# A change to a kernel

A Trainium2 kernel in raw Bass. Each change is traced through the code before it is run; then its result is given, and at the end why.

## The inputs

From the reference program:

~~~python
D_MODEL = 1024
BATCH = 1
SEQ = 512
DEPTH = 2
DEC_BATCH = 8
DEC_SEQ = 8
PAST_LEN = 4096
PAGE_SIZE = 128
H_RET = 4
DK_RET = D_MODEL // 8
DV_RET = D_MODEL // 4
D_RET_QK = H_RET * DK_RET
D_RET_V = H_RET * DV_RET
RET_CHUNK = 128
ROPE_BASE = 10000.0
D_LRU = D_MODEL
N_LRU_BLOCKS = 8
LRU_BLOCK = D_LRU // N_LRU_BLOCKS
CONV_W = 4
RG_C = 8.0
D_FF = 4 * D_MODEL
NORM_EPS = 1e-6
GN_EPS = 1e-5
D_IN = 2 * D_RET_QK + 2 * D_RET_V + 2 * D_LRU + 2 * D_MODEL
kernel_name = 'hybrid_retention_rglru_adaln_step'
_drawn_inputs = setup_inputs
def setup_inputs(seed: int = 0) -> dict:
    key = jax.random.key(seed)
    ks = jax.random.split(key, 32)
    f32 = jnp.float32
    def nrm(k, shape, scale):
        return jax.random.normal(k, shape, f32) * scale
    u = jax.random.uniform(ks[20], (DEPTH, D_LRU), f32, 0.9, 0.999)
    a0 = u ** (1.0 / RG_C)
    lru_lambda = jnp.log(a0) - jnp.log1p(-a0)
    return {
        'x_prompt': nrm(ks[0], (BATCH, SEQ, D_MODEL), 1.0),
        'x_sample': nrm(ks[1], (DEC_BATCH, DEC_SEQ, D_MODEL), 1.0),
        'c_prompt': nrm(ks[2], (BATCH, D_MODEL), 1.0),
        'c_sample': nrm(ks[3], (DEC_BATCH, D_MODEL), 1.0),
        'state_ret': nrm(ks[4], (DEPTH, DEC_BATCH, H_RET, DK_RET, DV_RET), 0.5),
        'state_lru': nrm(ks[5], (DEPTH, DEC_BATCH, D_LRU), 0.5),
        'state_conv': nrm(ks[6], (DEPTH, DEC_BATCH, CONV_W - 1, D_LRU), 1.0),
        'w_ada': nrm(ks[7], (DEPTH, D_MODEL, 6 * D_MODEL), 0.5 * D_MODEL ** -0.5),
        'b_ada': nrm(ks[8], (DEPTH, 6 * D_MODEL), 0.01),
        'norm1_g': 1.0 + nrm(ks[9], (DEPTH, D_MODEL), 0.02),
        'norm2_g': 1.0 + nrm(ks[10], (DEPTH, D_MODEL), 0.02),
        'w_in': nrm(ks[11], (DEPTH, D_MODEL, D_IN), D_MODEL ** -0.5),
        'w_proj_ret': nrm(ks[12], (DEPTH, D_RET_V, D_MODEL), D_RET_V ** -0.5),
        'w_proj_lru': nrm(ks[13], (DEPTH, D_LRU, D_MODEL), D_LRU ** -0.5),
        'w_out': nrm(ks[14], (DEPTH, D_MODEL, D_MODEL), D_MODEL ** -0.5),
        'conv_w': nrm(ks[15], (DEPTH, CONV_W, D_LRU), CONV_W ** -0.5),
        'conv_b': nrm(ks[16], (DEPTH, D_LRU), 0.01),
        'w_rg_a': nrm(ks[17], (DEPTH, N_LRU_BLOCKS, LRU_BLOCK, LRU_BLOCK), LRU_BLOCK ** -0.5),
        'b_rg_a': nrm(ks[18], (DEPTH, D_LRU), 0.01),
        'w_rg_x': nrm(ks[19], (DEPTH, N_LRU_BLOCKS, LRU_BLOCK, LRU_BLOCK), LRU_BLOCK ** -0.5),
        'b_rg_x': nrm(ks[21], (DEPTH, D_LRU), 0.01),
        'lru_lambda': lru_lambda,
        'w_mlp1': nrm(ks[22], (DEPTH, D_MODEL, D_FF), D_MODEL ** -0.5),
        'w_mlp2': nrm(ks[23], (DEPTH, D_FF, D_MODEL), D_FF ** -0.5),
        'final_g': 1.0 + nrm(ks[24], (D_MODEL,), 0.02),
    }
def setup_inputs(seed=0):
    import zlib
    import numpy as np
    out = dict(_drawn_inputs(seed))
    spreads = {}
    factors = {'norm2_g': 4.523, 'b_rg_a': 38.392, 'b_rg_x': 8.0, 'final_g': 8.224}
    for name, (base, spread) in spreads.items():
        noise = np.random.default_rng([zlib.crc32(name.encode()), seed]).standard_normal(out[name].shape)
        drawn = base * np.exp(spread * noise) if base else spread * noise
        out[name] = __import__('jax').numpy.asarray(drawn.astype(out[name].dtype))
    for name, factor in factors.items():
        out[name] = (out[name] * factor).astype(out[name].dtype)
    return out
~~~

## The kernel

This version passes the check below. Parts that the changes do not touch are left out, as marked.

~~~python
from contextlib import ExitStack
import numpy as np
import concourse.bass as bass
from concourse import mybir
F32 = mybir.dt.float32
F32R = mybir.dt.float32r
ALU = mybir.AluOpType
ACT = mybir.ActivationFunctionType
DM, SEQ, DEPTH, DB, DS, PAST = 1024, 512, 2, 8, 8, 4096
HEADS, DK, DV, CHUNK = 4, 128, 256, 128
NORM_EPS, GN_EPS, DEC_W = 1e-6, 1e-5, 4
KT = DM // 128
HALF_P, HALF_S = SEQ // 2, DB * DS // 2
HALF = HALF_P + HALF_S
TOK = 2 * HALF
GROUPS = 1 + DB
ADA_COLS = 6 * DM
# ... lines 18 to 23 stand in the diff
QUARTERS = 4
LAYER_TILES = AT_MLP + QUARTERS * 16
STREAM = DEPTH * LAYER_TILES + 4
_off = {}
_n = 0
for _name, _w in (("cos", TOK), ("sin", TOK), ("qdec", HEADS * (CHUNK + DS)), ("mask", HEADS * CHUNK),
                  ("mask_s", HEADS * NB_S), ("kdm", HEADS * DB), ("kdec", HEADS), ("cdec", HEADS),
                  ("cdec_s", HEADS), ("ident", 128), ("mean", 128)):
# ... lines 32 to 35 left out
class Chain:
    def __init__(self, eng, sem, base):
        self.eng, self.sem, self.base, self.n = eng, sem, base, 0
    def link(self, ins, carry=None):
        self.n += 1
        ins.then_inc(self.sem, 1)
        self.eng.wait_ge(self.sem, self.base + self.n)
        if carry is not None:
            carry(self.eng)
def one(buf, m):
    return buf[:, bass.ds(m, 1), :].rearrange("p o (a b) -> p (o a) b", a=2)
def prompt(tile):
    return tile[:, :, 0:HALF_P]
def sample(tile):
    return tile[:, :, HALF_P:HALF]
def build(nc, stream, ada_in, x_in, c_in, small_in, fg_in, h0_in, conv_in, wrg_in, state_in, const_in,
          y_out, ret_p_out, lru_out, conv_out, ret_s_out):
    ctx = ExitStack()
    with ctx:
        at = [(nc.sbuf_base + 31) // 32 * 32]
        def place(name, shape, dt=F32, offset=None):
            size = int(np.prod(shape[1:])) * 4
            if offset is None:
                offset = at[0]
                at[0] += (size + 31) // 32 * 32
                assert at[0] <= nc.sbuf_usable_end, (name, at[0])
            t = nc.alloc_sbuf_tensor_at(name, shape, dt, offset=offset)
            offs[name] = offset
            return t
# ... lines 65 to 74 left out
        qk = place("qk", [128, KT, TOK])
        o_t = place("o_t", [128, KT, TOK], F32, offs["b_hi"])
        tmp = place("tmp", [128, 8, TOK])
        side = place("side", [128, 2, 672])
        v_tok = place("v_tok", [128, SEQ // 128, DM], F32, offs["tmp"])
        v_s = place("v_s", [128, DM], F32, offs["side"])
        lo = offs["b_lo"]
        ada_raw = [place(f"ada_raw{n}", [128, 1024], F32, at_byte) for n, at_byte in
                   enumerate((offs["qk"] + 4 * TOK * 4, offs["qk"] + 4 * TOK * 4 + 4096, offs["side"], lo))]
        ada_row = place("ada_row", [128, 512], F32, lo + 4 * 4096)
        s_p = place("s_p", [128, 2, DV], F32, lo)
        on_p = place("on_p", [128, 2, DV], F32, lo + 2048)
        p_m = place("p_m", [128, 2, CHUNK], F32, lo + 4096)
        kd_p = place("kd_p", [128, 2, DK], F32, lo + 5120)
        k_st = place("k_st", [128, 2, 2, CHUNK], F32, lo + 6144)
        q_st = place("q_st", [128, 2, 2, CHUNK], F32, lo + 8192)
        s_s = place("s_s", [128, 2, DB, DV], F32, lo)
# ... lines 92 to 105 stand in the diff
        ada_sum = place("ada_sum", [128, 2, 4, GROUPS])
        scale1 = place("scale1", [128, KT, GROUPS])
        scale2 = place("scale2", [128, KT, GROUPS])
        c_act = place("c_act", [128, KT * GROUPS])
        sp_pos = place("sp_pos", [128, DEPTH * KT])
        sp_neg = place("sp_neg", [128, DEPTH * KT])
        half_ba = place("half_ba", [128, DEPTH * KT])
        half_bx = place("half_bx", [128, DEPTH * KT])
# ... lines 114 to 130 left out
        acc = [ctx.enter_context(nc.psum_tensor(f"acc{n}", [128, 2, 512], F32)) for n in range(2)]
        misc = ctx.enter_context(nc.psum_tensor("misc", [128, 4, 512], F32))
        def sem(name):
            return ctx.enter_context(nc.semaphore(name))
        raw_loaded = [sem(f"raw_loaded{n}") for n in range(4)]
        h_split, l_split, tile_done, acc_free = sem("h_split"), sem("l_split"), sem("tile_done"), sem("acc_free")
        small_loaded, const_loaded = sem("small_loaded"), sem("const_loaded")
        params_loaded, setup_act, setup_dve = sem("params_loaded"), sem("setup_act"), sem("setup_dve")
        c_loaded = sem("c_loaded")
        ada_loaded = [sem(f"ada_loaded{n}") for n in range(4)]
        ada_used, ada_copied = sem("ada_used"), sem("ada_copied")
        ada_turned, ada_out_ready, ada_ready, scales_ready = sem("ada_turned"), sem("ada_out_ready"), sem("ada_ready"), sem("scales_ready")
        squares_ready, square_chain, mean_ready, std_ready = sem("squares_ready"), sem("square_chain"), sem("mean_ready"), sem("std_ready")
        rstd_ready, xn_ready, xn_chain, h_rounded, h_ready = sem("rstd_ready"), sem("xn_ready"), sem("xn_chain"), sem("h_rounded"), sem("h_ready")
        qk_ready, v_turned, v_ready = sem("qk_ready"), sem("v_turned"), sem("v_ready")
        ma_ready = sem("ma_ready")
        stage_ready, scores_ready, masked_ready = sem("stage_ready"), sem("scores_ready"), sem("masked_ready")
        o_ready, s_ready, mv_ready, gstd_ready, norm_chain = sem("o_ready"), sem("s_ready"), sem("mv_ready"), sem("gstd_ready"), sem("norm_chain")
        on_ready, on_turned, o_t_ready, ret_p_stored = sem("on_ready"), sem("on_turned"), sem("o_t_ready"), sem("ret_p_stored")
        state_loaded, state_stored = [sem(f"state_loaded{n}") for n in range(2)], [sem(f"state_stored{n}") for n in range(2)]
        s_stage_ready, s_scores_ready, s_masked_ready = sem("s_stage_ready"), sem("s_scores_ready"), sem("s_masked_ready")
        s_o_ready, s_update_ready, s_state_ready = sem("s_o_ready"), sem("s_update_ready"), sem("s_state_ready")
        s_mv_ready, s_gstd_ready, s_chain, s_on_ready = sem("s_mv_ready"), sem("s_gstd_ready"), sem("s_chain"), sem("s_on_ready")
        s_turned, s_o_t_ready = sem("s_turned"), sem("s_o_t_ready")
        g_sig, g_gated, g_rounded, o_split = sem("g_sig"), sem("g_gated"), sem("g_rounded"), sem("o_split")
        ret_mixed = sem("ret_mixed")
        conv_chain, conv_kept = sem("conv_chain"), sem("conv_kept")
        wrg_loaded = [sem(f"wrg_loaded{n}") for n in range(2)]
        gates_ready, gates_read, r_ready, a_ready, e_ready, e_root = sem("gates_ready"), sem("gates_read"), sem("r_ready"), sem("a_ready"), sem("e_ready"), sem("e_root")
        lru_chain, cube_chain, cube_ready, gelu_tanh, gelu_ready = (
            sem("lru_chain"), sem("cube_chain"), sem("cube_ready"), sem("gelu_tanh"), sem("gelu_ready"))
        lru_u_ready, scans_done, y_ready, y_rounded = sem("lru_u_ready"), sem("scans_done"), sem("y_ready"), sem("y_rounded")
        mb_sig, m_ready, m_rounded, m_split = sem("mb_sig"), sem("m_ready"), sem("m_rounded"), sem("m_split")
# ... lines 164 to 170 stand in the diff
            "dve": (x_mlp, x_mixed, qk_ready, conv_kept, lru_u_ready, scans_done, y_ready, gelu_ready, s_ready),
            "act": (v_ready, o_t_ready, s_o_t_ready, gates_read, state_stored[0], state_stored[1], ret_p_stored),
            "pe": (o_ready, s_o_ready),
            "pool": (o_split,),
        }
        block = ctx.enter_context(nc.Block())
        @block.sync
        def _(sp):
            def load(t, slot):
                sp.dma_start(raw[:, slot, :], stream[bass.ds(t, 1)].rearrange("o p n -> (o p) n")).then_inc(raw_loaded[slot], 16)
            def load_range(lay, first, count):
                with sp.Fori(0, count // 4) as i:
                    for j in range(4):
                        sp.wait_ge(l_split, lay * LAYER_TILES + i * 4 + (first + j + 1))
                        load(lay * LAYER_TILES + i * 4 + (first + j + 4), j)
            def load_ada(lay, first, groups, left, count):
# ... lines 187 to 189 left out
                for j in range(4):
# ... lines 191 to 193 left out
                    load_tile(lay * (ADA_GROUPS * 4) + (first * 4 + j), j)
                with sp.Fori(0, groups - 1) as i:
                    for j in range(4):
                        load_tile(lay * (ADA_GROUPS * 4) + i * 4 + (first * 4 + j + 4), j)
            with sp.Fori(0, DEPTH) as lay:
                load_ada(lay, 0, ADA_FIRST, x_mlp, lay * 32 + 1)
                load_range(lay, 0, AT_MLP)
                load_ada(lay, ADA_FIRST, ADA_GROUPS - ADA_FIRST, tile_done, lay * LAYER_TILES + AT_MLP)
                load_range(lay, AT_MLP, LAYER_TILES - AT_MLP)
        @block.scalar
        def _(act):
            A = nc.scalar.activation
            for one_more in start_at_1["act"]:
                act.sem_inc(one_more, 1)
# ... lines 208 to 214 stand in the diff
            A(c_sig, c_raw, ACT.Sigmoid).then_inc(setup_act, 1)
            act.wait_ge(small_loaded, 16)
            lam = small[:, :, S_LAM:S_LAM + KT]
            e_abs, e_neg = tmp[:, 3, 0:16].rearrange("p (l k) -> p l k", l=2), tmp[:, 4, 0:16]
            A(e_abs, lam, ACT.Abs).then_inc(setup_act, 1)
            act.wait_ge(setup_act, 2)
            A(e_neg, tmp[:, 3, 0:16], ACT.Exp, scale=-1.0).then_inc(setup_act, 1)
# ... lines 222 to 226 left out
            def split_h(lay, off, i, j):
                act.wait_ge(tile_done, lay * LAYER_TILES + i * 4 + (off + j + 1))
                act.wait_ge(raw_loaded[(j + 2) % 4], lay * (LAYER_TILES * 4) + i * 16 + 16 * (off // 4 + (j + 2) // 4 + 1))
                A(weight_h[:, j % 2, :], raw[:, (j + 2) % 4, :], ACT.Copy).then_inc(h_split, 1)
            def copied(lay, off, i, j):
                act.wait_ge(acc_free, lay * LAYER_TILES + i * 4 + (off + j + 3))
# ... lines 233 to 236 left out
            def ada_row_out(n, g):
                act.wait_ge(ada_used, n * 4 + 8)
                A(ada_row[0:GROUPS, :], misc[0:GROUPS, 2 + g, :], ACT.Copy).then_inc(ada_copied, 1)
            def ada_sum_out(n, g):
                act.wait_ge(ada_turned, n + 1)
                act.wait_ge(ada_ready, n + 1)
                A(ada_sum[:, g], misc[:, 2 + g, 0:384].rearrange("p (q c) -> p q c", q=4)[:, :, 0:GROUPS], ACT.Copy).then_inc(ada_out_ready, 1)
            def ada_groups(lay, first, groups):
                with act.Fori(0, groups // 2) as i:
                    for g in range(2):
                        n = lay * ADA_GROUPS + i * 2 + (first + g)
                        ada_row_out(n, g)
                        ada_sum_out(n, g)
            def norm_std(lay, which):
                act.wait_ge(mean_ready, lay * 2 + which + 1)
                A(qk[:, 2, :].rearrange("p (a b) -> p a b", a=2), misc[:, 0:2, 0:HALF], ACT.Sqrt, bias=eps_n[:]).then_inc(std_ready, 1)
            def norm_tile(lay, which, m, scale, shift_at):
# ... lines 254 to 256 left out
                A(prompt(one(mix, m)), prompt(one(tmp, m)), ACT.Identity, bias=sh, scale=sc)
                A(prompt(one(h_hi, m)), prompt(one(tmp, m)), ACT.Identity, bias=sh, scale=sc)
                A(sample(one(h_hi, m)), sample(one(mix, m)), ACT.Copy).then_inc(h_rounded, 1)
            with act.Fori(0, DEPTH) as lay:
# ... lines 261 to 273 left out
                with act.Fori(0, 2) as i:
                    for j in range(4):
# ... lines 276 to 279 left out
                        A(v_s[0:NB_S, bass.ds(m * 128, 128)], misc[0:NB_S, 1, 0:128], ACT.Copy).then_inc(v_ready, 1)
                def o_evac(i, c, n):
                    act.wait_ge(on_turned, n + 1)
                    dst = o_t[:, bass.ds(i * 4, 4), (c // 2) * HALF + (c % 2) * CHUNK:(c // 2) * HALF + (c % 2) * CHUNK + CHUNK]
                    A(dst, misc[:, 3, :].rearrange("p (c d) -> p c d", c=4), ACT.Copy).then_inc(o_t_ready, 1)
# ... lines 285 to 288 left out
                for t in range(8):
# ... lines 290 to 297 left out
                    copied(lay, AT_MA, zero, t)
                    A(one(mix, zero + t), one(mix, zero + t), ACT.Sigmoid).then_inc(ma_ready, 1)
                    act.wait_ge(mv_ready, n + 1)
                    A(gstd[:], mv[:, :, 1], ACT.Sqrt, bias=eps_g[:]).then_inc(gstd_ready, 1)
# ... lines 302 to 311 left out
                for i in range(2):
                    for j in range(4):
# ... lines 314 to 320 left out
                        A(one(tmp, zero + m), acc[j % 2][:, :, 0:HALF], ACT.Sigmoid).then_inc(g_sig, 1)
                        if j % 2 == 0:
                            act.wait_ge(s_mv_ready, n + 1)
                            A(gstd[0:NB_S, 0:1], mv[0:NB_S, 0, 1:2], ACT.Sqrt, bias=eps_g[0:NB_S]).then_inc(s_gstd_ready, 1)
                        else:
                            act.wait_ge(s_turned, n + 1)
                            for half in range(2):
                                last = A(sample(one(o_t, zero + i * 4 + (2 * e + half))), misc[:, 1, 256 + 64 * half:320 + 64 * half].rearrange("p (a b) -> p a b", a=2), ACT.Copy)
                            last.then_inc(s_o_t_ready, 1)
                            act.wait_ge(s_state_ready, n * 4 + 4)
                            act.dma_start(ret_s_out[bass.ds(lay, 1), :, bass.ds(i * 2 + e, 1)].rearrange("l b h p n -> p (l b h) n"), s_s[:, e]).then_inc(state_stored[e], 16)
                for e in range(2):
                    act.wait_ge(state_stored[e], lay * 32 + 32 + 1)
# ... lines 334 to 339 stand in the diff
                def lru_gates(m, slot):
                    lm = lay * 8 + m
                    col = lambda b: b[:, bass.ds(lm, 1)]
                    t0, t1, t2, t3 = (tmp[:, q, :].rearrange("p (a b) -> p a b", a=2) for q in (4, 5 + slot, 6 - slot, 7))
                    act.wait_ge(lru_u_ready, lm + 1)
                    act.wait_ge(gates_ready, lm + 1)
                    A(t0, misc[:, 0:2, 0:HALF], ACT.Tanh, bias=col(half_ba), scale=0.5)
                    A(t1, misc[:, 2:4, 0:HALF], ACT.Tanh, bias=col(half_bx), scale=0.5).then_inc(gates_read, 1)
# ... lines 348 to 350 left out
                    A(t2, t0, ACT.Tanh, scale=col(sp_pos))
                    A(t3, t0, ACT.Exp, scale=col(sp_neg)).then_inc(a_ready, 1)
                    act.wait_ge(e_ready, lm + 1)
                    A(t0, t0, ACT.Sqrt, scale=0.25).then_inc(e_root, 1)
                def gelu(t):
                    act.wait_ge(cube_ready, lay * 8 + (t + 1))
                    A(side[:, t % 2, 0:TOK], side[:, t % 2, 0:TOK], ACT.Tanh, scale=0.7978845608028654).then_inc(gelu_tanh, 1)
# ... lines 358 to 366 left out
                with act.Fori(0, 2) as i:
                    for j in range(4):
# ... lines 369 to 371 left out
                        A(one(tmp, m), acc[j % 2][:, :, 0:HALF], ACT.Sigmoid).then_inc(mb_sig, 1)
                        A(one(b_hi, m), one(qk, m), ACT.Copy).then_inc(y_rounded, 1)
# ... lines 374 to 377 left out
                act.wait_ge(tile_done, lay * LAYER_TILES + (AT_LRU + 8))
                for m in range(KT):
                    act.wait_ge(m_ready, lay * 8 + m + 1)
                    A(one(b_hi, zero + m), one(mix, zero + m), ACT.Copy).then_inc(m_rounded, 1)
# ... lines 382 to 393 left out
                with act.Fori(0, QUARTERS) as qt:
                    with act.Fori(0, 2) as i:
                        for j in range(4):
# ... lines 397 to 399 left out
                            A(one(b_hi, m), tmp[:, 2 + j % 2, :].rearrange("p (a b) -> p a b", a=2), ACT.Copy).then_inc(u_rounded, 1)
# ... lines 401 to 403 left out
            act.wait_ge(mean_ready, 2 * DEPTH + 1)
            A(qk[:, 2, :].rearrange("p (a b) -> p a b", a=2), misc[:, 0:2, 0:HALF], ACT.Sqrt, bias=eps_n[:]).then_inc(std_ready, 1)
            act.wait_ge(y_ready, DEPTH * 8 + 1)
            act.wait_ge(conv_kept, DEPTH * 8 + 1)
            act.dma_start(lru_out, lru_c[:]).then_inc(stored, 16)
            act.dma_start(conv_out, conv_c[:]).then_inc(stored, 16)
# ... lines 410 to 412 left out
            for j in range(2):
                act.wait_ge(wrg_loaded[j], 16 * (DEPTH * KT // 2 + 1))
# ... lines 415 to 417 left out
        def _(dve):
            V = nc.vector
            dve.sem_inc(acc_free, 2)
            for one_more in start_at_1["dve"]:
                dve.sem_inc(one_more, 1)
# ... lines 423 to 425 left out
            V.tensor_tensor(c_act[:], tmp[:, 0, 0:KT * GROUPS], tmp[:, 1, 0:KT * GROUPS], ALU.mult).then_inc(setup_dve, 1)
# ... lines 427 to 431 left out
            ch = Chain(dve, setup_dve, 1)
# ... lines 433 to 448 left out
            V.memset(qk[:, 0, :], 0.0).then_inc(setup_dve, 1)
            with dve.Fori(0, KT) as m:
                row = x[:, bass.ds(m, 1), :].rearrange("p o n -> p (o n)")
                V.tensor_tensor(qk[:, 1, :], row, row, ALU.mult).then_inc(first_squares, 1)
                dve.wait_ge(first_squares, m * 2 + 1)
                V.tensor_tensor(qk[:, 0, :], qk[:, 0, :], qk[:, 1, :], ALU.add).then_inc(first_squares, 1)
                dve.wait_ge(first_squares, m * 2 + 2)
            dve.sem_inc(squares_ready, 1)
# ... lines 457 to 461 left out
            def split_l(lay, off, i, j):
                dve.wait_ge(h_split, lay * LAYER_TILES + i * 4 + (off + j + 3))
                V.tensor_tensor(weight_l[:, j % 2, :], raw[:, (j + 2) % 4, :], weight_h[:, j % 2, :].bitcast(F32), ALU.subtract).then_inc(l_split, 1)
            def done(lay, off, i, j):
                dve.wait_ge(tile_done, lay * LAYER_TILES + i * 4 + (off + j + 1))
            def copied(lay, off, i, j):
                dve.wait_ge(acc_free, lay * LAYER_TILES + i * 4 + (off + j + 3))
            def norm(lay, which, scale, shift_at):
# ... lines 470 to 476 left out
                def normed(m, base):
                    ch = Chain(dve, xn_chain, base)
# ... lines 479 to 484 left out
                    V.tensor_tensor(hs, xs, sh, ALU.add).then_inc(xn_ready, 1)
                with dve.Fori(0, KT) as m:
                    normed(m, n * 16 + m * 2)
            with dve.Fori(0, DEPTH) as lay:
                dve.wait_ge(x_mlp, lay * 32 + 1)
                carry(dve)
                def gains(scale, seg, g_at):
                    gb = small[:, bass.ds(lay, 1), g_at:g_at + KT].rearrange("p o k -> p (o k)").unsqueeze(2).to_broadcast([128, KT, GROUPS])
                    V.scalar_tensor_tensor(scale[:], ada[:, seg * KT:(seg + 1) * KT, :], 1.0, gb, ALU.add, ALU.mult).then_inc(scales_ready, 1)
# ... lines 494 to 497 left out
                for off, factor in ((AT_Q, 1.0), (AT_K, DK ** -0.5)):
                    for j in range(4):
# ... lines 500 to 507 left out
                        V.scalar_tensor_tensor(t2[64:128], a[0:64], factor, sin[0:64], ALU.mult, ALU.mult).then_inc(acc_free, 1)
                        copied(lay, off, 0, j)
                        V.tensor_tensor(qk[:, off - AT_Q + j, :], o_t[:, c0, :], o_t[:, c0 + 1, :], ALU.add).then_inc(qk_ready, 1)
                with dve.Fori(0, 2) as i:
                    for j in range(4):
                        done(lay, AT_V, i, j)
                        dst = o_t[:, 2 + j % 2, :]
                        V.tensor_copy(dst[:, 0:SEQ].rearrange("p (a b) -> p a b", a=2), prompt(acc[j % 2]))
                        V.tensor_copy(dst[:, SEQ:TOK].rearrange("p (a b) -> p a b", a=2), sample(acc[j % 2])).then_inc(acc_free, 1)
                        split_l(lay, AT_V, i, j)
                with dve.Fori(0, 2) as i:
                    dve.wait_ge(ret_p_stored, lay * 32 + i * 16 + 1)
                    V.memset(s_p[:], 0.0)
                    for c in range(4):
# ... lines 522 to 529 left out
                        V.tensor_copy(one(mix, i * 4 + c), acc[c % 2][:, :, 0:HALF]).then_inc(acc_free, 1)
                        split_l(lay, AT_MA, i, c)
                        dve.wait_ge(o_ready, n + 1 + 1)
                        for e in range(2):
                            last = V.scalar_tensor_tensor(s_p[:, e, :], s_p[:, e, :], cdec[:, bass.ds(i * 2 + e, 1)], misc[:, 2, e * 256:e * 256 + 256], ALU.mult, ALU.add)
                        last.then_inc(s_ready, 1)
                        ch = Chain(dve, norm_chain, n * 2)
                        V.bn_stats(bst[:, 0, :], misc[:, 1, 0:256])
                        ch.link(V.bn_stats(bst[:, 1, :], misc[:, 1, 256:512]), carry)
# ... lines 539 to 541 left out
                        ch.link(V.reciprocal(grs[:], gstd[:]))
# ... lines 543 to 545 left out
                with dve.Fori(0, 2) as i:
                    for j in range(4):
# ... lines 548 to 554 left out
                        kt = misc[0:NB_S, 0, 128:256].unsqueeze(1).to_broadcast([NB_S, DB // 2, DK])
                        km = kdm[:, bass.ds(h, 1), 4 * (j % 2):4 * (j % 2) + 4].rearrange("p o b -> p (o b)").unsqueeze(2).to_broadcast([NB_S, DB // 2, DK])
# ... lines 557 to 559 left out
                        V.tensor_tensor(one(tmp, m), acc[j % 2][:, :, 0:HALF], one(tmp, m), ALU.mult).then_inc(acc_free, 1)
                        ch = Chain(dve, s_chain, n * 2)
                        if j % 2 == 0:
                            dve.wait_ge(s_o_ready, n + 1 + 1)
                            ch.link(V.bn_stats(bst[0:NB_S, 0, :], o), carry)
                            V.bn_aggr(mv[0:NB_S, 0, :], bst[0:NB_S, 0, :]).then_inc(s_mv_ready, 1)
                        for pair in (0, 1) if j % 2 == 0 else (2, 3):
                            dve.wait_ge(s_update_ready, n * 4 + (pair + 1))
                            s = s_s[:, e, 2 * pair:2 * pair + 2, :].rearrange("p b n -> p (b n)")
                            V.scalar_tensor_tensor(s, s, cdec_s[:, bass.ds(h, 1)], misc[:, 2 + pair % 2, :], ALU.mult, ALU.add).then_inc(s_state_ready, 1)
                        if j % 2 == 0:
                            dve.wait_ge(s_gstd_ready, n + 1)
                            ch.link(V.reciprocal(grs[0:NB_S, 0:1], gstd[0:NB_S, 0:1]))
                            V.tensor_scalar(on_s[0:NB_S], o, mv[0:NB_S, 0, 0:1], grs[0:NB_S, 0:1], ALU.subtract, ALU.mult).then_inc(s_on_ready, 1)
# ... lines 574 to 606 stand in the diff
                    t1v = t1.rearrange("p (a b) -> p a b", a=2)
                    dve.wait_ge(gates_read, n + 1 + 1)
                    V.tensor_scalar(t0, t0, 0.5, 0.5, ALU.mult, ALU.add).then_inc(r_ready, 1)
                    V.scalar_tensor_tensor(t1v, t1v, 1.0, one(qk, m), ALU.add, ALU.mult)
                    dve.wait_ge(a_ready, n + 1)
                    Chain(dve, lru_chain, n * 5).link(V.tensor_tensor(t0, t3, t3, ALU.mult))
                    V.scalar_tensor_tensor(t0, t0, 1.0, t2, ALU.add, ALU.mult).then_inc(e_ready, 1)
                def lru_rest(m, slot, gelus, at_slot):
                    n = lay * 8 + m
                    t0, t1, t3 = (tmp[:, q, :] for q in (4, 5 + slot, 7))
                    a, u = (v.rearrange("p (a b) -> p a b", a=2) for v in (t3, t1))
                    h = one(qk, m)
                    ch = Chain(dve, lru_chain, n * 5 + 1)
                    dve.wait_ge(e_root, n + 1)
# ... lines 621 to 627 stand in the diff
                    V.tensor_tensor_scan(h[:, 1, 0:HALF_P], a[:, 1, 0:HALF_P], u[:, 1, 0:HALF_P], h[:, 0, HALF_P - 1:HALF_P], ALU.mult, ALU.add)
                    for q in range(2):
                        last = V.tensor_tensor_scan(h[:, q, HALF_P:HALF], a[:, q, HALF_P:HALF], u[:, q, HALF_P:HALF], 0.0, ALU.mult, ALU.add)
                    ch.link(last)
                    V.tensor_copy(lru_c[:, bass.ds(lay * 8 + m, 1), 0:1].rearrange("p o q -> p (o q)"), h[:, 1, HALF_P - 1:HALF_P])
                    V.tensor_copy(lru_c[:, bass.ds(lay * 8 + m, 1), 1:GROUPS].rearrange("p o (a b) -> p (o a) b", a=2),
                                  sample(h).rearrange("p a (b t) -> p a b t", t=DS)[:, :, :, DS - 1]).then_inc(scans_done, 1)
                    dve.wait_ge(scans_done, n + 1 + 1)
                    dve.wait_ge(gelu_ready, gelus + 1)
                    V.scalar_tensor_tensor(h, one(tmp, at_slot), 0.5, h, ALU.mult, ALU.mult).then_inc(y_ready, 1)
                def gelu(t):
                    dve.wait_ge(gelu_tanh, lay * 8 + (t + 1))
                    V.scalar_tensor_tensor(tmp[:, t % 4, :], side[:, t % 2, 0:TOK], 1.0, tmp[:, t % 4, :], ALU.add, ALU.mult).then_inc(gelu_ready, 1)
# ... lines 641 to 646 left out
                for t in range(16):
                    done(lay, AT_GL, zero, t)
# ... lines 649 to 652 left out
                    if t < 8:
                        dve.wait_ge(y_ready, lay * 8 + (t // 2 + t // 7) + 1)
                        V.tensor_copy(tmp[:, t % 4, :].rearrange("p (a b) -> p a b", a=2), acc[t % 2][:, :, 0:HALF]).then_inc(acc_free, 1)
                    else:
                        dve.wait_ge(ma_ready, lay * 8 + 8)
                        V.tensor_tensor(one(mix, zero + t - 8), acc[t % 2][:, :, 0:HALF], one(mix, zero + t - 8), ALU.mult).then_inc(acc_free, 1)
# ... lines 659 to 663 left out
                with dve.Fori(0, 2) as i:
                    for j in range(4):
# ... lines 666 to 669 left out
                        V.tensor_tensor(one(b_lo, m), one(qk, m), one(b_hi, m).bitcast(F32), ALU.subtract).then_inc(acc_free, 1)
                def merge(i, j):
                    m = i * 4 + j
                    done(lay, AT_LRU, i, j)
                    V.tensor_tensor(one(tmp, m), acc[j % 2][:, :, 0:HALF], one(tmp, m), ALU.mult).then_inc(acc_free, 1)
                    copied(lay, AT_LRU, i, j)
                    V.tensor_tensor(one(mix, m), one(mix, m), one(tmp, m), ALU.add).then_inc(m_ready, 1)
                def split_merged(m):
                    dve.wait_ge(m_rounded, lay * 8 + m + 1)
                    V.tensor_tensor(one(b_lo, zero + m), one(mix, zero + m), one(b_hi, zero + m).bitcast(F32), ALU.subtract).then_inc(m_split, 1)
# ... lines 680 to 691 left out
                def gated_add(j, m, gate_at, base, signal, left):
# ... lines 693 to 698 left out
                    V.tensor_tensor(ts.rearrange("p (a b t) -> p a b t", a=2, t=DS), sample(a).rearrange("p a (b t) -> p a b t", t=DS), gs, ALU.mult).then_inc(acc_free, 1)
                    base()
                    xs = sample(one(x, m))
                    V.tensor_tensor(xs, xs, ts.rearrange("p (a b) -> p a b", a=2), ALU.add).then_inc(signal, 1)
# ... lines 703 to 711 left out
                with dve.Fori(0, QUARTERS) as qt:
                    with dve.Fori(0, 2) as i:
                        for j in range(4):
                            n, m = lay * 32 + qt * 8 + i * 4 + j, i * 4 + j
                            done(lay, AT_MLP, qt * 4 + i, j)
                            V.tensor_scalar(tmp[:, j % 2, :].rearrange("p (a b) -> p a b", a=2), acc[j % 2][:, :, 0:HALF], 0.0, None, ALU.max).then_inc(acc_free, 1)
                            split_l(lay, AT_MLP, qt * 4 + i, j)
                            dve.wait_ge(u_rounded, n + 1)
                            V.tensor_tensor(one(b_lo, m), tmp[:, 2 + j % 2, :].rearrange("p (a b) -> p a b", a=2), one(b_hi, m).bitcast(F32), ALU.subtract).then_inc(u_split, 1)
# ... lines 721 to 729 left out
            dve.wait_ge(std_ready, 2 * DEPTH + 1)
            V.reciprocal(qk[:, 3, :], qk[:, 2, :]).then_inc(rstd_ready, 1)
            dve.wait_ge(rstd_ready, 2 * DEPTH + 1)
            with dve.Fori(0, KT) as m:
                flat = lambda b: b[:, bass.ds(m, 1), :].rearrange("p o n -> p (o n)")
                V.scalar_tensor_tensor(flat(tmp), flat(x), fg[:, bass.ds(m, 1)], qk[:, 3, :], ALU.mult, ALU.mult).then_inc(y_done, 1)
        @block.gpsimd
        def _(pool):
            G = nc.gpsimd
            def sum_squares(wait, chain):
                with pool.Fori(0, KT) as m:
                    wait(m)
                    flat = x[:, bass.ds(m, 1), :].rearrange("p o n -> p (o n)")
                    G.tensor_tensor(qk[:, 1, :], flat, flat, ALU.mult).then_inc(square_chain, 1)
                    pool.wait_ge(square_chain, chain + m * 2 + 1)
                    G.tensor_tensor(qk[:, 0, :], qk[:, 0, :], qk[:, 1, :], ALU.add).then_inc(square_chain, 1)
                    pool.wait_ge(square_chain, chain + m * 2 + 2)
                pool.sem_inc(squares_ready, 1)
            def add_bias(n, at_q, g):
                pool.wait_ge(ada_out_ready, n + 1)
                bias = small[:, bass.ds(lay, 1), bass.ds(at_q, 4)].rearrange("p o q -> p (o q)").unsqueeze(2).to_broadcast([128, 4, GROUPS])
                G.tensor_tensor(ada[:, bass.ds(at_q, 4), :], ada_sum[:, g], bias, ALU.add).then_inc(ada_ready, 1)
# ... lines 752 to 755 left out
            def lower(which, m):
                pool.wait_ge(h_rounded, lay * 16 + (which * KT + 1) + m)
                carry(pool)
                G.tensor_tensor(one(h_lo, m), one(mix, m), one(h_hi, m).bitcast(F32), ALU.subtract).then_inc(h_ready, 1)
            pool.sem_inc(ada_ready, 2)
            for one_more in start_at_1["pool"]:
                pool.sem_inc(one_more, 1)
# ... lines 763 to 765 left out
            with pool.Fori(0, DEPTH) as lay:
# ... lines 767 to 785 left out
                with pool.Fori(0, 4) as h:
# ... lines 787 to 789 left out
                    dst = q_sm[:].rearrange("p (a b s) -> p a b s", a=2, s=72)[:, :, :, 0:DS]
                    src = sample(one(qk, h)).rearrange("p a (b t) -> p a b t", t=DS)
# ... lines 792 to 795 left out
                with pool.Fori(0, KT) as m:
                    n = lay * 8 + m
                    pool.wait_ge(s_o_t_ready, lay * 4 + 4 + 1)
                    pool.wait_ge(acc_free, lay * LAYER_TILES + (AT_XL + 2))
                    G.tensor_tensor(one(tmp, m), one(tmp, m), one(o_t, m), ALU.mult).then_inc(g_gated, 1)
                    pool.wait_ge(g_rounded, n + 1)
                    carry(pool)
                    G.tensor_tensor(one(b_lo, m), one(tmp, m), one(b_hi, m).bitcast(F32), ALU.subtract).then_inc(o_split, 1)
                with pool.Fori(0, 2) as i:
                    for j in range(4):
                        n = lay * 8 + i * 4 + j
                        arg, g = side[:, j % 2, 0:TOK], tmp[:, j, :]
                        pool.wait_ge(acc_free, lay * LAYER_TILES + i * 4 + (AT_GL + j + 3))
                        pool.wait_ge(gelu_ready, lay * 8 + i * 4 + max(j - 1, 0) + 1)
                        pool.wait_ge(conv_kept, lay * 8 + 8 + 1)
# ... lines 811 to 813 left out
                        G.tensor_scalar(arg, arg, 0.044715, 1.0, ALU.mult, ALU.add).then_inc(cube_chain, 1)
# ... lines 815 to 817 left out
                pool.wait_ge(acc_free, lay * LAYER_TILES + (AT_LRU + 2))
                carry(pool)
                G.memset(qk[:, 0, :], 0.0).then_inc(square_chain, 1)
# ... lines 821 to 830 left out
                with pool.Fori(0, QUARTERS) as qt:
                    with pool.Fori(0, 4) as i:
                        for j in range(2):
                            n = lay * 32 + qt * 8 + i * 2 + j
                            pool.wait_ge(acc_free, lay * LAYER_TILES + qt * 16 + i * 2 + (AT_MLP + j + 3))
# ... lines 836 to 839 left out
                    G.memset(qk[:, 0, :], 0.0).then_inc(square_chain, 1)
# ... lines 841 to 844 left out
        def _(pe):
            M = nc.tensor.matmul
            pe.sem_inc(ada_used, 4)
            for one_more in start_at_1["pe"]:
                pe.sem_inc(one_more, 1)
            def stream_tile(lay, off, i, j, rhs_hi, rhs_lo, ready=None):
                pe.wait_ge(l_split, lay * LAYER_TILES + i * 4 + (off + j + 1))
                pe.wait_ge(acc_free, lay * LAYER_TILES + i * 4 + (off + j + 1))
# ... lines 853 to 860 left out
                last.then_inc(tile_done, 1)
# ... lines 862 to 871 left out
            with pe.Fori(0, DEPTH) as lay:
# ... lines 873 to 901 left out
                def turn_v(n, j):
                    pe.wait_ge(acc_free, n[0] + (j + 3))
                    pe.wait_ge(v_ready, n[1] + j + 1)
                    src = o_t[:, 2 + j % 2, :]
                    for c in range(4):
                        nc.tensor.transpose(misc[:, 0, c * 128:(c + 1) * 128], src[:, c * 128:(c + 1) * 128], ident)
                    nc.tensor.transpose(misc[0:NB_S, 1, 0:128], src[:, SEQ:TOK], ident).then_inc(v_turned, 1)
# ... lines 909 to 989 left out
                def gates(m, slot, turn):
                    n = lay * 8 + m
                    if turn == 1:
                        pe.wait_ge(conv_kept, n + 1 + 1)
# ... lines 994 to 1029 left out
            mean_square(DEPTH * 5 + 1)
def constants():
    t = np.zeros((128, NCONST), np.float32)
    def put(name, value):
        a, b = _off[name]
        value = np.asarray(value, np.float32)
        t[:value.shape[0], a:b] = value.reshape(value.shape[0], -1)
    half = DK // 2
    inv = np.float32(10000.0) ** (-np.arange(half, dtype=np.float32) / np.float32(half))
    pos_p = np.arange(SEQ, dtype=np.float32).reshape(2, HALF_P)
    pos_s = np.tile(np.float32(PAST) + np.arange(DS, dtype=np.float32), DB).reshape(2, HALF_S)
    pos = np.concatenate([pos_p, pos_s], axis=1)
    ang = (pos[None] * inv[:, None, None]).astype(np.float32).astype(np.float64)
    put("cos", np.concatenate([np.cos(ang)] * 2))
    put("sin", np.concatenate([np.sin(ang), -np.sin(ang)]))
    log_g = np.log1p(-np.exp2(-5.0 - np.arange(HEADS)))
    idx, ids = np.arange(CHUNK), np.arange(DS)
    q = np.concatenate([np.exp((idx + 1.0)[None] * log_g[:, None]), np.exp((ids + 1.0)[None] * log_g[:, None])], axis=1)
# ... lines 1048 to 1053 left out
    same = (tok[None, :] // DS == tok[:, None] // DS) & (diff >= 0)
    put("mask_s", np.where(same[:, None], np.exp(np.maximum(diff, 0)[:, None] * log_g[None, :, None]), 0.0))
    own = tok[:, None] // DS == np.arange(DB)[None, :]
    put("kdm", own[:, None, :] * np.exp((DS - 1.0 - tok % DS)[:, None, None] * log_g[None, :, None]))
    put("kdec", np.exp((CHUNK - 1.0 - idx)[:, None] * log_g[None]))
    put("cdec", np.broadcast_to(np.exp(CHUNK * log_g), (128, HEADS)))
    put("cdec_s", np.broadcast_to(np.exp(DS * log_g), (128, HEADS)))
    put("ident", np.eye(128))
    put("mean", np.full((128, 128), 1.0 / DM))
    return t
def tiles(w):
    return w.reshape(KT, 128, -1, 128).transpose(2, 1, 0, 3).reshape(-1, 128, 1024)
def ada_tiles(w):
    return w.reshape(4, 2, 128, ADA_GROUPS, 512).transpose(3, 0, 2, 1, 4).reshape(-1, 128, 1024)
# ... lines 1068 to 1073 stand in the diff
    a = {k: np.asarray(v) for k, v in inputs.items()}
    w = []
    for l in range(DEPTH):
        z = a["w_in"][l]
        cut = lambda lo, hi: tiles(z[:, lo:hi])
        w += [cut(0, 2048), cut(5120, 6144), cut(2048, 3072), cut(3072, 4096), cut(4096, 5120),
              tiles(a["w_proj_ret"][l]), cut(6144, 7168), tiles(a["w_proj_lru"][l]), tiles(a["w_out"][l])]
        w1, w2 = tiles(a["w_mlp1"][l]), a["w_mlp2"][l]
        for q in range(QUARTERS):
            w += [w1[q * 8:(q + 1) * 8], tiles(w2[q * 1024:(q + 1) * 1024])]
    w.append(w[0][:STREAM - DEPTH * LAYER_TILES])
    w_ada = np.concatenate([ada_tiles(a["w_ada"][l]) for l in range(DEPTH)])
    stream = np.concatenate(w)
    xp = per_feature(a["x_prompt"][0]).reshape(128, KT, 2, HALF_P)
    xs = per_feature(a["x_sample"].reshape(NB_S, DM)).reshape(128, KT, 2, HALF_S)
    small = np.concatenate([
        a["b_ada"].reshape(DEPTH, 48, 128), a["norm1_g"].reshape(DEPTH, KT, 128), a["norm2_g"].reshape(DEPTH, KT, 128),
        a["conv_w"].reshape(DEPTH, DEC_W * KT, 128)] + [a[n].reshape(DEPTH, KT, 128) for n in ("conv_b", "b_rg_a", "b_rg_x", "lru_lambda")], axis=1)
    w_rg = np.concatenate([a["w_rg_a"], a["w_rg_x"]], axis=3).reshape(DEPTH * KT, 128, 256)
    arrays = {
        "stream": stream,
        "ada_in": w_ada,
        "x_in": np.ascontiguousarray(np.concatenate([xp, xs], axis=3).reshape(128, KT, TOK)),
# ... lines 1097 to 1104 stand in the diff
    }
    outs = {
        "y_out": (128, KT, TOK), "ret_p_out": (DEPTH * HEADS, DK, DV), "lru_out": (128, DEPTH * KT, GROUPS),
        "conv_out": (128, DEPTH * KT, GROUPS, 3), "ret_s_out": (DEPTH, DB, HEADS, DK, DV),
    }
    nc = bacc.Bacc("TRN2", target_bir_lowering=False, num_devices=1)
    ins = [nc.dram_tensor(n, v.shape, F32, kind="ExternalInput").ap() for n, v in arrays.items()]
# ... lines 1112 to 1114 left out
    y = np.asarray(r["y_out"]).reshape(128, KT, 2, HALF)
    rows = lambda t: t.transpose(2, 3, 1, 0).reshape(-1, DM)
    lru = np.asarray(r["lru_out"]).reshape(128, DEPTH, KT, GROUPS).transpose(1, 3, 2, 0).reshape(DEPTH, GROUPS, DM)
    conv = np.asarray(r["conv_out"]).reshape(128, DEPTH, KT, GROUPS, 3).transpose(1, 3, 4, 2, 0).reshape(DEPTH, GROUPS, 3, DM)
    return (rows(y[..., :HALF_P]).reshape(1, SEQ, DM), rows(y[..., HALF_P:]).reshape(DB, DS, DM),
            np.asarray(r["ret_p_out"]).reshape(DEPTH, 1, HEADS, DK, DV), lru[:, :1], conv[:, :1],
            np.asarray(r["ret_s_out"]), lru[:, 1:], conv[:, 1:])
~~~

## The check

Each version is built for the chip and then run in the instruction-level simulator with its race detector on. The run must end, and the outputs must be finite and agree with the reference within bounds. A version can fail by a data race, a semaphore race, a deadlock, NaN or inf, wrong values, a read of memory that it has not written, or a refusal by the build. The simulator fills memory that was never written with NaN and refuses most reads of bytes that still belong to an earlier tile.

## Change 1, to the kernel above

~~~diff
--- before.py
+++ after.py
@@ -18,6 +18,9 @@
 ADA_GROUPS = ADA_COLS // 512
 ADA_FIRST = ADA_GROUPS * 5 // 6
 NB_S = DB * DS
+PAD = DEC_W - 1
+STRIP = PAD + SEQ + DB * (PAD + DS)
+TAPS = STRIP - PAD
 AT_Q, AT_K, AT_V = 0, 4, 8
 AT_MA, AT_G, AT_XL, AT_GL, AT_RET, AT_MB, AT_LRU, AT_OUT = (16 + 8 * n for n in range(8))
 AT_MLP = AT_OUT + 8
@@ -92,14 +95,13 @@
         k_ss = place("k_ss", [128, NB_S], F32, lo + 16640)
         on_s = place("on_s", [128, DV], F32, lo + 16896)
         wrg = place("wrg", [128, 2, 256])
+        taps = place("taps", [128, STRIP])
         kd_s = place("kd_s", [128, DB // 2, DK])
         q_sm = place("q_sm", [128, DB * 72])
         p_ms = place("p_ms", [128, 128])
         const = place("const", [128, NCONST])
         small = place("small", [128, DEPTH, NSMALL])
         fg = place("fg", [128, KT])
-        h0 = place("h0", [128, DEPTH * KT, DB])
-        conv0 = place("conv0", [128, DEPTH * KT, DB, 3])
         lru_c = place("lru_c", [128, DEPTH * KT, GROUPS])
         conv_c = place("conv_c", [128, DEPTH * KT, GROUPS, 3])
         ada = place("ada", [128, 6 * KT, GROUPS])
@@ -164,7 +166,7 @@
         gate_chain, x_mixed, x_mlp = sem("gate_chain"), sem("x_mixed"), sem("x_mlp")
         u_ready, u_rounded, u_split = sem("u_ready"), sem("u_rounded"), sem("u_split")
         y_done, stored, waited = sem("y_done"), sem("stored"), sem("waited")
-        first_squares = sem("first_squares")
+        first_squares, strip_ready, hist_ready = sem("first_squares"), sem("strip_ready"), sem("hist_ready")
         def carry(eng):
             eng.sem_inc(waited, 1)
         start_at_1 = {
@@ -208,7 +210,7 @@
             act.dma_start(tmp[:, 0, 0:KT * GROUPS], c_in).then_inc(c_loaded, 16)
             act.dma_start(small[:], small_in).then_inc(small_loaded, 16)
             act.dma_start(const[:], const_in).then_inc(const_loaded, 16)
-            for dst, src in [(x[:], x_in), (fg[:], fg_in), (h0[:], h0_in), (conv0[:], conv_in)]:
+            for dst, src in [(x[:], x_in), (fg[:], fg_in), (lru_c[:], h0_in), (conv_c[:], conv_in)]:
                 act.dma_start(dst, src).then_inc(params_loaded, 16)
             act.wait_ge(c_loaded, 16)
             c_raw, c_sig, c_silu = (tmp[:, n, 0:KT * GROUPS] for n in range(3))
@@ -334,6 +336,14 @@
                 with act.Fori(0, 2) as i:
                     for j in range(4):
                         n, m = lay * 8 + i * 4 + j, i * 4 + j
+                        act.wait_ge(tile_done, lay * LAYER_TILES + i * 4 + (AT_XL + j + 1))
+                        act.wait_ge(conv_kept, lay * 8 + i * 4 + max(j - 1, 0) + 1)
+                        act.wait_ge(acc_free, lay * LAYER_TILES + i * 4 + (AT_XL + j + 2))
+                        a = acc[j % 2][:, :, 0:HALF]
+                        A(side[:, j % 2, PAD:PAD + SEQ].rearrange("p (a b) -> p a b", a=2), prompt(a), ACT.Copy)
+                        fresh = side[:, j % 2, PAD + SEQ:STRIP].rearrange("p (a b t) -> p a b t", a=2, t=PAD + DS)[:, :, :, PAD:PAD + DS]
+                        A(fresh, sample(a).rearrange("p a (b t) -> p a b t", t=DS), ACT.Copy).then_inc(strip_ready, 1)
+                        act.sem_inc(acc_free, 1)
                         split_h(lay, AT_XL, i, j)
                         act.wait_ge(g_gated, n + 1)
                         A(one(b_hi, m), one(tmp, m), ACT.Copy).then_inc(g_rounded, 1)
@@ -574,33 +584,28 @@
                 with dve.Fori(0, 2) as i:
                     for j in range(4):
                         n, m = lay * 8 + i * 4 + j, i * 4 + j
-                        a = acc[j % 2][:, :, 0:HALF]
-                        pad = side[:, j % 2, 0:515]
-                        flat_s = side[:, j % 2, 516:604]
-                        pad_s = flat_s.rearrange("p (b t) -> p b t", t=11)
-                        cs = side[:, j % 2, 604:668]
+                        strip = side[:, j % 2, 0:STRIP]
+                        rows_s = strip[:, PAD + SEQ:STRIP].rearrange("p (b t) -> p b t", t=PAD + DS)
+                        kept = conv_c[:, bass.ds(lay * 8 + m, 1), 1:GROUPS, :].rearrange("p o b t -> p (o b) t")
                         w = lambda k: small[:, bass.ds(lay, 1), bass.ds(m + (S_CW + 8 * k), 1)].rearrange("p o q -> p (o q)")
                         bcol = small[:, bass.ds(lay, 1), bass.ds(m + S_CB, 1)].rearrange("p o q -> p (o q)")
                         split_l(lay, AT_XL, i, j)
-                        done(lay, AT_XL, i, j)
                         dve.wait_ge(conv_kept, lay * 8 + i * 4 + max(j - 1, 0) + 1)
-                        V.memset(pad[:, 0:3], 0.0)
-                        V.tensor_copy(pad_s[:, :, 0:3], conv0[:, bass.ds(lay * 8 + m, 1)].rearrange("p o b t -> p (o b) t"))
-                        V.tensor_copy(pad[:, 3:515].rearrange("p (a b) -> p a b", a=2), prompt(a))
-                        V.tensor_copy(flat_s.rearrange("p (a b t) -> p a b t", a=2, t=11)[:, :, :, 3:11], sample(a).rearrange("p a (b t) -> p a b t", t=DS)).then_inc(acc_free, 1)
-                        copied(lay, AT_XL, i, j)
-                        ch = Chain(dve, conv_chain, n * 4)
-                        out = prompt(one(qk, m))
-                        win = lambda k: pad[:, k:k + 512].rearrange("p (a b) -> p a b", a=2)
-                        csv = cs.rearrange("p (b t) -> p b t", t=DS)
-                        V.tensor_scalar(out, win(0), w(0), bcol, ALU.mult, ALU.add)
-                        ch.link(V.tensor_scalar(csv, pad_s[:, :, 0:8], w(0), bcol, ALU.mult, ALU.add))
-                        for k in range(1, 4):
-                            V.scalar_tensor_tensor(out, win(k), w(k), out, ALU.mult, ALU.add)
-                            ch.link(V.scalar_tensor_tensor(csv, pad_s[:, :, k:k + 8], w(k), csv, ALU.mult, ALU.add))
-                        V.tensor_copy(sample(one(qk, m)), cs.rearrange("p (a b) -> p a b", a=2))
-                        V.tensor_copy(conv_c[:, bass.ds(lay * 8 + m, 1), 0, :].rearrange("p o t -> p (o t)"), pad[:, 512:515])
-                        V.tensor_copy(conv_c[:, bass.ds(lay * 8 + m, 1), 1:GROUPS, :].rearrange("p o b t -> p (o b) t"), pad_s[:, :, 8:11]).then_inc(conv_kept, 1)
+                        V.memset(strip[:, 0:PAD], 0.0)
+                        V.tensor_copy(rows_s[:, :, 0:PAD], kept).then_inc(hist_ready, 1)
+                        dve.wait_ge(hist_ready, n + 1)
+                        dve.wait_ge(strip_ready, n + 1)
+                        ch = Chain(dve, conv_chain, n * (DEC_W - 1))
+                        ch.link(V.tensor_scalar(taps[:, 0:TAPS], strip[:, 0:TAPS], w(0), bcol, ALU.mult, ALU.add))
+                        for k in range(1, DEC_W - 1):
+                            ch.link(V.scalar_tensor_tensor(taps[:, 0:TAPS], strip[:, k:k + TAPS], w(k), taps[:, 0:TAPS], ALU.mult, ALU.add))
+                        halves = lambda v: v.rearrange("p (a b) -> p a b", a=2)
+                        by_group = lambda v: v[:, PAD + SEQ:STRIP].rearrange("p (a b t) -> p a b t", a=2, t=PAD + DS)
+                        V.scalar_tensor_tensor(prompt(one(qk, m)), halves(strip[:, PAD:PAD + SEQ]), w(PAD), halves(taps[:, 0:SEQ]), ALU.mult, ALU.add)
+                        V.scalar_tensor_tensor(sample(one(qk, m)).rearrange("p a (b t) -> p a b t", t=DS), by_group(strip)[:, :, :, PAD:PAD + DS], w(PAD),
+                                               by_group(taps)[:, :, :, 0:DS], ALU.mult, ALU.add)
+                        V.tensor_copy(conv_c[:, bass.ds(lay * 8 + m, 1), 0, :].rearrange("p o t -> p (o t)"), strip[:, SEQ:SEQ + PAD])
+                        V.tensor_copy(kept, rows_s[:, :, DS:DS + PAD]).then_inc(conv_kept, 1)
                 def lru_first(m, slot):
                     n = lay * 8 + m
                     t0, t1, t2, t3 = (tmp[:, q, :] for q in (4, 5 + slot, 6 - slot, 7))
@@ -621,7 +626,7 @@
                     V.tensor_tensor(t1, t1, t0, ALU.mult).then_inc(lru_u_ready, 1)
                     first = lambda b: sample(b).rearrange("p a (b t) -> p a b t", t=DS)[:, :, :, 0]
                     hz = bst[:, :, 0:4]
-                    ch.link(V.tensor_tensor(hz, first(a), h0[:, bass.ds(lay * 8 + m, 1), :].rearrange("p o (a b) -> p (o a) b", a=2), ALU.mult))
+                    ch.link(V.tensor_tensor(hz, first(a), lru_c[:, bass.ds(lay * 8 + m, 1), 1:GROUPS].rearrange("p o (a b) -> p (o a) b", a=2), ALU.mult))
                     V.memset(first(a), 0.0)
                     ch.link(V.tensor_tensor(first(u), first(u), hz, ALU.add))
                     ch.link(V.tensor_tensor_scan(h[:, 0, 0:HALF_P], a[:, 0, 0:HALF_P], u[:, 0, 0:HALF_P], 0.0, ALU.mult, ALU.add))
@@ -1068,6 +1073,8 @@
 def per_feature(a):
     a = np.moveaxis(a, -1, 0)
     return np.ascontiguousarray(np.moveaxis(a.reshape((KT, 128) + a.shape[1:]), 0, 1))
+def behind_prompt(a):
+    return np.ascontiguousarray(np.concatenate([np.zeros_like(a[:, :, :1]), a], axis=2))
 def kernel(**inputs):
     import concourse.bacc as bacc
     from concourse.bass_utils import run_bass_kernel_spmd as run
@@ -1097,8 +1104,8 @@
         "c_in": np.ascontiguousarray(per_feature(np.concatenate([a["c_prompt"], a["c_sample"]])).reshape(128, KT * GROUPS)),
         "small_in": np.ascontiguousarray(small.transpose(2, 0, 1)),
         "fg_in": np.ascontiguousarray(a["final_g"].reshape(KT, 128).T),
-        "h0_in": np.ascontiguousarray(a["state_lru"].reshape(DEPTH, DB, KT, 128).transpose(3, 0, 2, 1).reshape(128, DEPTH * KT, DB)),
-        "conv_in": np.ascontiguousarray(a["state_conv"].reshape(DEPTH, DB, 3, KT, 128).transpose(4, 0, 3, 1, 2).reshape(128, DEPTH * KT, DB, 3)),
+        "h0_in": behind_prompt(a["state_lru"].reshape(DEPTH, DB, KT, 128).transpose(3, 0, 2, 1).reshape(128, DEPTH * KT, DB)),
+        "conv_in": behind_prompt(a["state_conv"].reshape(DEPTH, DB, 3, KT, 128).transpose(4, 0, 3, 1, 2).reshape(128, DEPTH * KT, DB, 3)),
         "wrg_in": np.concatenate([w_rg, w_rg[:2]]),
         "state_in": a["state_ret"],
         "const_in": constants(),
~~~

### Trace

1. The diff, hunk by hunk.
   - Constants: PAD = 3, STRIP = 3+512+88 = 603, TAPS = 600.
   - SBUF: `taps` [128,603] is added; `h0` and `conv0` are removed.
   - Semaphores: `strip_ready` and `hist_ready` are added.
   - Setup DMAs: `h0_in` goes into `lru_c`, `conv_in` into `conv_c`.
   - ScalarE, XL loop: three waits, two PSUM→`side` copies, then `act.sem_inc(acc_free, 1)`.
   - VectorE, XL loop: the PSUM copies, `done` and `copied` go; one strip-wide filter comes; `conv_chain` base becomes n*3.
   - `lru_rest`: the initial state is read from `lru_c`.
   - Host: `behind_prompt` adds a zero group.

2. Shapes of the loads. `h0_in` was (128,16,8), now (128,16,9), equal to `lru_c`. `conv_in` was (128,16,8,3), now (128,16,9,3), equal to `conv_c`. Still four DMAs, 64 on `params_loaded`. The VectorE wait on them is in left-out lines; x, loaded in the same list, is squared at once by VectorE. No printed line writes either buffer before its own m is handled.

3. Space. `taps` takes 2412 bytes, rounded to 2432. Gone are 16*8*4 = 512 and 16*24*4 = 1536. Growth is 384 bytes. Estimate: eight [8,576] buffers 147456, `raw` 16384, `weight_h` and `weight_l` 16384, `side` 5376, `wrg` 2048, `kd_s` 2048, `q_sm` 2304, `p_ms` 512, `const` 11072, `small` 1024, `fg` 32, `lru_c` 576, `conv_c` 1728, `ada` 1728, `ada_sum` 288, scales 576, `c_act` 288, four parameter tables 256, `taps` 2432: 212512. About 224 bytes of statistics buffers give 212736. The Trainium skill's SBUF page puts the usable size near 208 KiB, 212992. Some of these sizes and `sbuf_base` are not printed, so the total is not exact. It stays a small open risk; no printed line exceeds the limit.

4. Indices. The prompt strip is columns 3..514 and zeros sit in 0..2. Sample row b starts at 515+11b: history in 3 columns, then 8 fresh. The last column is 602. Reads `strip[:, k:k+TAPS]` reach 2+599 = 601, all written. Is `taps` read past 599? For b = 7, t = 7 the index is 515+77+7 = 599, the last written. The view reaches 602 but the slice `0:DS` leaves 600..602 out.

5. Values. taps[x] sums w(0..2)*strip[x+k], and the last operation adds w(3)*strip[x+3]. For the prompt that is `strip[:, PAD:PAD+SEQ]`; for samples, columns 3..10 of each row. Mixed sums at 512..514 are never used. Kept prompt inputs are columns 512..514, inputs 509..511; kept sample inputs are row columns 8..10. All match the removed code. Slot width is 672 ≥ 603.

6. Early release of PSUM. `act.sem_inc(acc_free, 1)` follows the activations without a wait on `strip_ready`. The Trainium skill's PSUM page says a sequencer increment can fire while the earlier engine instruction is in flight. Can PE then overwrite acc[j%2] during the read? Take tile t = AT_XL+0; the next writer of acc[0] is t+2. PE waits `l_split` ≥ t+3 there. That count comes from VectorE `split_l(AT_XL,0)`, which waits `h_split` ≥ t+3, incremented by the activation in `split_h`, issued after both strip copies. That page gives ScalarE a strict FIFO queue, and that increment is engine-attached and fires on completion. So PE's write of t+2 stands behind the read through `h_split` and `l_split`. At t = AT_XL+7 the next writer is GL tile 1, which needs the count made by `split_l(AT_XL,7)`. The early increment alone would be unsafe, but it is not the only gate.

7. Order of increments on `acc_free`. It starts at 2, so ≥ t+2 means t releases. ScalarE waits that before its own increment, hence after VectorE's last G release. Could VectorE's GL tile 0 release overtake ScalarE's for XL 7? VectorE passed `split_l(AT_XL,1,3)`, whose `h_split` came from an activation behind that `sem_inc` in ScalarE's stream. The increments are totally ordered. Pool's wait for AT_XL+2 is met by the G releases alone.

8. Slots of `side`. `conv_kept` starts at 1.
   - n = 0, 1: wait ≥ 1.
   - n = 2: ≥ 2, conv 0 finished, slot 0 free.
   - n = 3: ≥ 3, conv 1 finished.
   - n = 4, 5: ≥ 5, convs 0..3 finished.
   - n = 7: ≥ 7, convs 0..5 finished.

   Layer 1 adds 8 throughout. Before n = 0, `side` holds `v_s`, read by PE. ScalarE has waited `s_state_ready` for the last pair and `s_turned`, both behind PE's sample work. Afterwards Pool waits for `conv_kept` ≥ lay*8+9 before the GELU argument.

9. Two engines write interleaved columns of one slot: ScalarE columns 3..10 of each row, VectorE 0..2. Bytes are disjoint; moreover VectorE's writes follow `split_l`, which stands behind ScalarE's copies of that trip. VectorE's reads follow `strip_ready` ≥ n+1 and `hist_ready` ≥ n+1. Without `done`, the `qk` writes still follow `strip_ready`, behind ScalarE's `tile_done` wait.

10. `taps` has one slot. Trip n+1 writes it while trip n's last two multiply-adds read it? `hist_ready` of n+1 is attached to an operation behind them on VectorE and is waited before the write. Inside a trip there are 3 links, matching `n * (DEC_W - 1)`: waits 3n+1..3n+3.

11. Deadlock. ScalarE at n = 4 needs conv 3; conv 3 needs `h_split` and `strip_ready` of n = 3, both already issued. `g_gated` depends on Pool, ScalarE's `g_rounded` and the G releases. PE tile t needs release t−2 and the split made at t−2. No wait points forward.

12. `kept` is read into the strip before `hist_ready`, overwritten at the end of the trip. `lru_c` 1..8 is read through `ch.link`, later links follow, and only then the copy writes it. View [128,2,4] equals `hz`.

13. Operands. ScalarE reads PSUM and writes fp32 SBUF. The sample multiply-add uses three free dims, as `gated_add` does for `tensor_tensor`; the pages give three 3-D patterns for that layout. It takes two SBUF inputs starting at partition 0.

14. Weighing. The riskiest access is ScalarE's unguarded PSUM read, closed by `act.sem_inc` being followed by `split_h` and by PE's `l_split` wait. What remains is the tight space and the unseen `params_loaded` wait. The forecast is that the version passes.

Verdict before the run: it passes the check (chance of passing: 82 in 100).

### Result

The version passed the check.

## Why change 1 passed

A near version deadlocked:

~~~text
DeadlockException: Deadlock detected!
simulate(): machine quiescent with 5 timeline(s) still parked — deadlock:
  Core 0: DVE waits for an instruction of its own.
  The program has branches, so an instruction said to be still to come may never run.
  Core 0: DVE is stuck at I-9246 (FusedRegOps, just before kernel.py:601): conv_chain (Sem170) is 4 and must be >= 5. DVE I-2768 (TensorScalarPtr, kernel.py:599) adds 1 on each pass of its loop, and DVE is stuck in that loop at I-9246; 11 more instructions would add to it.
[cut]
~~~

From that version to this one:

~~~diff
--- before.py
+++ after.py
@@ -596,5 +596,5 @@
                         dve.wait_ge(hist_ready, n + 1)
                         dve.wait_ge(strip_ready, n + 1)
-                        ch = Chain(dve, conv_chain, n * 4)
+                        ch = Chain(dve, conv_chain, n * (DEC_W - 1))
                         ch.link(V.tensor_scalar(taps[:, 0:TAPS], strip[:, 0:TAPS], w(0), bcol, ALU.mult, ALU.add))
                         for k in range(1, DEC_W - 1):
~~~

The count could most easily have broken in the chain on `conv_chain`. The removed code linked four times per trip and used base `n * 4`. The new trip links three times: once for the `tensor_scalar`, then for `k` = 1 and 2 in `range(1, DEC_W - 1)`. The last tap is no longer linked. `Chain(dve, conv_chain, n * (DEC_W - 1))` gives base 3n, so trip n waits for 3n+1, 3n+2 and 3n+3, exactly what its own instructions supply.

The near version kept `n * 4`. Trip 0 leaves the semaphore at 3. The first link of trip 1 raises it to 4 but waits for 4+1 = 5, which is the message's "is 4 and must be >= 5". The missing increments come from VectorE instructions behind that wait. The rule comes from the code of `Chain.link`: it waits for `self.base + self.n`, so the base must equal the increments already made on that semaphore, here the links of all earlier trips.

The other exposed place is `act.sem_inc(acc_free, 1)`, which can fire before the PSUM copies complete. PE's next write to that bank also waits for `l_split`. That count needs the `h_split` activation, issued behind the copies on ScalarE, whose queue is strict FIFO by the Trainium skill's PSUM page. Without that second gate: not run.

On a chip. No chip run of this version is shown, and a pass in the simulator leaves that open.

The trace in hindsight. The forecast was right. Step 10 decided the place that the near version breaks: "there are 3 links, matching `n * (DEC_W - 1)`". Step 6 rightly closed the early PSUM release. Recounted: the space sum 212512 from its listed parts, growth 384 bytes, and the `conv_kept` thresholds 1, 1, 2, 3, 5, 5, 7 for the trips listed. Steps 2 and 3 rested on left-out lines (the `params_loaded` wait, buffer sizes), step 8 partly on PE lines not printed; step 13 leaned on a pattern limit given for another instruction's layout. The pass settles that the build found space and accepted the operands, and that no race was reported on `lru_c`, `conv_c` or `side` in the simulator.

To carry over. When a rewrite changes how many links a trip of a semaphore chain makes, recount them and check that the base per trip is the same number. Where a bare `sem_inc` releases a PSUM bank, find the completion-attached increment that also gates the next writer.
